# A change to a kernel

A Trainium2 kernel in raw Bass. Each change is traced through the code before it is run; then its result is given, and at the end why.

## The inputs

From the reference program:

~~~python
D_MODEL = 1024
BATCH = 1
SEQ = 512
DEPTH = 1
CHUNK = 64
Q_BLOCK = 128
EPS = 1e-6
H_A = 4
DH_A = 64
W_A = H_A * 2 * DH_A
H_B = 8
DH_B = 64
W_B = H_B * DH_B
H_I = 4
D_I = 64
TOPK_MAX = 256
N_MEM = 256
H_X = 4
DH_X = D_MODEL // H_X
N_GROUPS = 4
EXP_PER_GROUP = 8
N_EXPERTS = N_GROUPS * EXP_PER_GROUP
TOP_K_INNER = 2
D_EXPERT = 512
MOE_BLOCK = 256
IN_WIDTHS = (H_A * 2 * DH_A, H_A * 2 * DH_A, H_A * 2 * DH_A, H_B * DH_B, DH_B, DH_B, H_I * D_I, D_I, H_I)
D_IN = sum(IN_WIDTHS)
IN_SPLITS = tuple(sum(IN_WIDTHS[:i + 1]) for i in range(len(IN_WIDTHS) - 1))
kernel_name = "hybrid_diff_dsa_hiermoe_block"
_drawn_inputs = setup_inputs
def setup_inputs(seed: int = 0) -> dict:
    key = jax.random.key(seed)
    ks = jax.random.split(key, 32)
    def nrm(k, shape, scale):
        return jax.random.normal(k, shape, jnp.float32) * scale
    def gain(k, shape):
        return 1.0 + 0.02 * jax.random.normal(k, shape, jnp.float32)
    L, D = DEPTH, D_MODEL
    return {
        "x": nrm(ks[0], (BATCH, SEQ, D), 1.0),
        "mem": nrm(ks[1], (BATCH, N_MEM, D), 1.0),
        "mix_norm": gain(ks[2], (L, D)),
        "w_in": nrm(ks[3], (L, D, D_IN), D ** -0.5),
        "lam_q1": nrm(ks[4], (L, DH_A), 0.1),
        "lam_k1": nrm(ks[5], (L, DH_A), 0.1),
        "lam_q2": nrm(ks[6], (L, DH_A), 0.1),
        "lam_k2": nrm(ks[7], (L, DH_A), 0.1),
        "diff_subln": gain(ks[8], (L, 2 * DH_A)),
        "w_branch_a": nrm(ks[9], (L, W_A, D), W_A ** -0.5),
        "w_branch_b": nrm(ks[10], (L, W_B, D), W_B ** -0.5),
        "w_gate": nrm(ks[11], (L, D, 2 * D), D ** -0.5),
        "b_gate": nrm(ks[12], (L, 2 * D), 0.02),
        "w_out": nrm(ks[13], (L, D, D), D ** -0.5),
        "cross_norm": gain(ks[14], (L, D)),
        "mem_norm": gain(ks[15], (L, D)),
        "w_cq": nrm(ks[16], (L, D, D), D ** -0.5),
        "w_ckv": nrm(ks[17], (L, D, 2 * D), D ** -0.5),
        "w_co": nrm(ks[18], (L, D, D), D ** -0.5),
        "ffn_norm": gain(ks[19], (L, D)),
        "w_group": nrm(ks[20], (L, D, N_GROUPS), D ** -0.5),
        "b_group": nrm(ks[21], (L, N_GROUPS), 0.01),
        "w_router": nrm(ks[22], (L, D, N_EXPERTS), D ** -0.5),
        "b_router": nrm(ks[23], (L, N_EXPERTS), 0.01),
        "w1": nrm(ks[24], (L, N_EXPERTS, D, D_EXPERT), D ** -0.5),
        "w3": nrm(ks[25], (L, N_EXPERTS, D, D_EXPERT), D ** -0.5),
        "w2": nrm(ks[26], (L, N_EXPERTS, D_EXPERT, D), D_EXPERT ** -0.5),
        "final_norm": gain(ks[27], (D,)),
    }
def setup_inputs(seed=0):
    import zlib
    import numpy as np
    out = dict(_drawn_inputs(seed))
    spreads = {}
    factors = {'lam_q2': 2.759,
     'b_gate': 4.429,
     'cross_norm': 6.169,
     'mem_norm': 8.0,
     'b_group': 56.736,
     'b_router': 33.808,
     'final_norm': 9.706,
     'ffn_norm': 8.0}
    for name, (base, spread) in spreads.items():
        noise = np.random.default_rng([zlib.crc32(name.encode()), seed]).standard_normal(out[name].shape)
        drawn = base * np.exp(spread * noise) if base else spread * noise
        out[name] = __import__('jax').numpy.asarray(drawn.astype(out[name].dtype))
    for name, factor in factors.items():
        out[name] = (out[name] * factor).astype(out[name].dtype)
    return out
~~~

## The kernel

This version passes the check below. Parts that the changes do not touch are left out, as marked.

~~~python
# ... lines 1 to 3 stand in the diff
EPS = 1e-6
D = 1024
SEQ = 512
P = 128
KT = D // P
TT = SEQ // P
CHUNK = 64
H_A, DH_A = 4, 64
H_B, DH_B = 8, 64
H_I, D_I = 4, 64
K_SEL = min(256, SEQ // 4)
N_MEM = 256
# ... lines 16 to 19 left out
NE = NG * EPG
DE = 512
BLK = 64
TOPK = 2
# ... lines 24 to 26 left out
NOQ = NQ - NE // 2
# ... lines 28 to 35 left out
def build(nc, x, mem, mix_norm, w_in, lam_q1, lam_k1, lam_q2, lam_k2, diff_subln, w_branch_a, w_branch_b,
# ... lines 37 to 45 left out
    def at(name, shape, dtype, start, offset=0):
        return nc.alloc_sbuf_tensor_at(name, shape, dtype, offset=start + offset)
    KB = 1024
    R_RAW = region(48 * KB)
    R_W = region(32 * KB)
    R_A = region(32 * KB)
    R_B = region(32 * KB)
    R_C = region(41 * KB)
    R_H = region(16 * KB)
    R_S = region(8 * KB - 1200)
    WORK1, DIST, ZERO = R_S, R_S + KB, R_S + 3 * KB
    small_at = [4 * KB]
    WCH = 2048
# ... lines 59 to 62 left out
    E_SLOTS = [R_A, R_RAW + 32 * KB, R_B, R_RAW, R_RAW + 16 * KB, R_W + 16 * KB * CO_PART, R_W + 16 * KB * (1 - CO_PART), R_B + 16 * KB, R_A + 16 * KB]
    NS = len(E_SLOTS)
    eraw = [at(f"eraw{s}", [P, 2 * WCH], f32, a) for s, a in enumerate(E_SLOTS)]
# ... lines 66 to 71 left out
    xf = at("xf", [P, TT, D], f32, R_A, 16 * KB)
# ... lines 73 to 100 left out
    gain_o = at("gain_o", [P, D], f32, R_C, 4 * KB)
    RT = 1988
    rt = at("rt", [P, RT], f32, R_C, 8 * KB)
    NW = 64
# ... lines 105 to 115 left out
    XT = [at(f"XT{b}", [P, KT, P], f32, R_C, (24, 8)[b] * KB) for b in (0, 1)]
    sg = at("sg", [P, DE], f32, R_C, 20 * KB)
    Hs = at("Hs", [P, DE], f32, R_C, 22 * KB)
    HT = at("HT", [P, 4, P], f32, R_C, 28 * KB)
    gg = at("gg", [P, DE], f32, R_C, 30 * KB)
# ... lines 121 to 127 stand in the diff
    gg_o = at("gg_o", [P, 4, BLK], f32, R_C, 21 * KB)
    XTo = at("XTo", [P, KT, BLK], f32, R_C, 24 * KB)
# ... lines 130 to 143 left out
    one_lane = at("one_lane", [P, TOPK * TT, P], bf16, R_C, 34 * KB)
    one_pair = at("one_pair", [P, TOPK * TT, NE // 2], f32, R_C, 36 * KB)
    by_p = at("by_p", [P, TOPK * TT, NE // 2], bf16, R_C, 36 * KB + 512)
    by_tile = at("by_tile", [P, TOPK * TT, NE // 2], bf16, R_C, 36 * KB + 768)
    by_gate = [at(f"by_gate{i}", [P, TOPK * TT, NE // 2], bf16, R_C, 37 * KB + 256 * i) for i in range(3)]
# ... lines 149 to 158 left out
    def small(name, shape, dtype=f32):
# ... lines 160 to 164 left out
        assert small_at[0] <= 8 * KB - 1200, small_at
        return t
# ... lines 167 to 172 stand in the diff
    ones_f = at("ones_f", [P, P], f32, ZERO)
    neglam = small("neglam", [P, 4])
    ss = small("ss", [P, 16])
    rs = small("rs", [P, 16])
    nw = small("nw", [P, 16])
    vv = small("vv", [P, 16])
    sqr = small("sqr", [P, 16])
# ... lines 180 to 183 left out
    g12 = small("g12", [P, TOPK, TT])
    slot_f = small("slot_f", [P, TOPK * TT])
    twice = small("twice", [P, TOPK * TT])
    x_at = small("x_at", [P, NE // 2], i32)
    lane_col = small("lane_col", [P, 1])
    pair_slots = small("pair_slots", [P, NE // 2])
    pair_gates = small("pair_gates", [P, NE // 2])
    gate_part = [small(f"gate_part{i}", [P, TOPK * TT], bf16) for i in range(3)]
    gate_rest = small("gate_rest", [P, TOPK * TT])
    lane = small("lane", [P, P])
# ... lines 194 to 226 left out
    xrows = nc.dram_tensor("xrows", (SEQ, D), f32).ap()
    ps = [nc.alloc_psum_tensor(f"ps{b}", [P, 512], f32) for b in range(8)]
# ... lines 229 to 241 left out
        for half in (0, 1):
# ... lines 243 to 269 left out
    for n, (_, parts) in enumerate(chunks):
# ... lines 271 to 273 left out
        ncol, parts = chunks[n]
# ... lines 275 to 277 left out
    UNITS = A_UNITS + B_UNITS
# ... lines 279 to 394 left out
    use, fills = {}, [0]
    def fill(*key):
        use[key] = (fills[0] % 8, fills[0] // 8)
# ... lines 398 to 402 left out
        elif s in use:
            continue
        elif kind in ("cols", "xT", "mT", "cT", "fm", "vbwi", "vbwiT", "index", "yT", "rank", "x_at", "av"):
# ... lines 406 to 411 left out
        elif s in (("part", 0), ("part", TT - 1)):
# ... lines 413 to 422 left out
        elif kind in ("merge_a", "merge_b"):
            fill("merge", *s[1:], "ab".index(kind[-1]))
        elif kind in ("cscore", "ctr", "cav"):
            for m in (0, 1):
                fill(*s, m)
    bank_uses = [max([n + 1 for b, n in use.values() if b == bank] or [0]) for bank in range(8)]
    sem = nc.alloc_semaphore
# ... lines 430 to 436 stand in the diff
    const_done, keys_copied = sem("const_done"), sem("keys_copied")
    lam_sum, lam_exp = sem("lam_sum"), sem("lam_exp")
    router_scaled, h2_rooted = sem("router_scaled"), sem("h2_rooted")
    n_sum, n_mean, n_root, n_out = (sem(n) for n in ("norm_sum", "norm_mean", "norm_root", "norm_out"))
# ... lines 441 to 450 left out
    blk_loaded, xt_done, xt_kept, e_wused = sem("blk_loaded"), sem("xt_done"), sem("xt_kept"), sem("e_wused")
    sg_done, gg_done, h_done, turned, ht_kept = sem("sg_done"), sem("gg_done"), sem("h_done"), sem("turned"), sem("ht_kept")
    y_half, yh_kept, yl_kept, s_done = sem("y_half"), sem("yh_kept"), sem("yl_kept"), sem("s_done")
    comb_made, comb_added = sem("comb_made"), sem("comb_added")
    over_loaded, over_pe, over_act, over_dve = (sem(f"over_{n}") for n in ("loaded", "pe", "act", "dve"))
    xf_pooled = sem('xf_pooled')
    xf_stored, x_tab, x_found = sem("xf_stored"), sem("x_tab"), sem("x_found")
    diag_made, rows_made, gate_tab, gates_found = sem("diag_made"), sem("rows_made"), sem("gate_tab"), sem("gates_found")
    rows_spread = sem("rows_spread")
    cleared = sem("cleared")
    over_seen, over_clear, over_tab, over_chain = sem("over_seen"), sem("over_clear"), sem("over_tab"), sem("over_chain")
# ... lines 462 to 468 stand in the diff
    for name, tiles in (("x", TT), ("ya", 1), ("mem", MT), ("h1", TT), ("h2", TT), ("out", TT)):
        NORM_NO[name] = roots[0] + 1
        roots[0] += {"x": TT // 2, "h2": TT, "out": TT // 2}.get(name, 1)
        NORMS[name] = tiles
        OUT_UPTO[name] = sum(NORMS.values())
        SUM_UPTO[name] = sum(n for a, n in NORMS.items() if a != "ya")
# ... lines 475 to 480 left out
    halves = [s[1] for s in steps if s[0] == "tm" and s[3] == 0]
# ... lines 482 to 490 left out
        elif n in CH_BR:
# ... lines 492 to 497 left out
    NPAIR = NE // 2
    SEQ_W = []
    for p in range(NPAIR + 1):
        for q, c in ((p, 0), (p, 1), (p - 1, 4), (p - 1, 5), (p, 2), (p, 3)):
            if 0 <= q < NPAIR:
                SEQ_W += [(2 * q, c), (2 * q + 1, c)]
# ... lines 504 to 534 stand in the diff
    def comb_bank(p, j):
# ... lines 536 to 543 stand in the diff
    w2v_last = w2[0].rearrange("e (k p) n -> e p k n", p=P)
    def expert_src(e, c, n):
        v = (w1v, w3v, w2v)[c // 2]
        if c >= 4 and isinstance(e, int) and e // 2 == NPAIR - 1:
            v = w2v_last
        rows = 4 if c < 4 else 2
        k = slice(rows * (c % 2), rows * (c % 2 + n))
        if isinstance(e, int):
            return v[e, :, k]
        return v[bass.ds(e, 1), :, k].rearrange("e p k n -> (e p) k n")
    def row_tile(kk):
# ... lines 555 to 560 stand in the diff
    with block:
        @block.sync
        def _(sp):
            sp.dma_start(crows[0:8, :], mix_norm[0].rearrange("(k p) -> k p", p=P)).then_inc(in_loaded, 16)
# ... lines 565 to 571 left out
            def load_chunk(n):
                if n >= RING:
                    sp.wait_ge(w_lo, n - RING + 1)
                ncol, parts = chunks[n]
# ... lines 576 to 588 stand in the diff
                    sp.wait_ge(bank_full[b], n + 1)
                    sp.dma_start(gain_x[:, :], ffn_norm[0].rearrange("(p k) -> p k", k=KT)).then_inc(gain_loaded, 16)
                    sp.dma_start(gain_o[:, :], final_norm.partition_broadcast(P)).then_inc(gain_loaded, 16)
                    sp.dma_start(wr[:, :, 0:NG], w_group[0].rearrange("(k p) n -> p k n", p=P)).then_inc(gain_loaded, 16)
# ... lines 593 to 607 left out
            for n, places in ((3, (0, 1)), (4, (2,))):
                sp.wait_ge(w_lo, [c for c in range(NCH) if c % RING in places][-1] + 1)
                load_place(n)
            sp.wait_ge(*used_when(CH_CO[1]))
# ... lines 612 to 626 stand in the diff
                with sp.Fori(NE, n_over + NE) as i:
                    e = sp.value_load(over_i[0:1, bass.ds(i - (NE - 1), 1)], min_val=0, max_val=NE - 1)
                    sp.wait_ge(e_wused, len(SEQ_W))
# ... lines 630 to 636 stand in the diff
        @block.gpsimd
        def _(pool):
            links = [0]
            def link(ins):
                links[0] += 1
                ins.then_inc(pool_chain, 1)
                pool.wait_ge(pool_chain, links[0])
# ... lines 644 to 663 left out
            pool.wait_ge(bank_full[b], n + 1)
            link(pool.memset(wr[:, :, NG + NE:], 0.0))
            link(pool.memset(ones[:, :], 2.0))
            link(pool.affine_select(out=tri[:, :], in_=ones[:, :], compare_op=ALU.is_gt, fill=0.0,
# ... lines 668 to 686 stand in the diff
            take_pair(1)
            for p in range(2, NPAIR):
# ... lines 689 to 692 left out
            with pool.If(n_over > 0):
                with pool.Fori(NE, n_over + NE) as i:
                    pool.wait_ge(over_found, i - (NE - 1))
                    pool.sem_inc(over_seen, 1)
                    pool.memset(blk[0:BLK, :], 0.0).then_inc(over_clear, 1)
                    pool.wait_ge(over_clear, i - (NE - 1))
                    pool.sem_inc(over_seen, 1)
# ... lines 700 to 708 stand in the diff
                b, n = use[key]
                act.wait_ge(bank_full[b], n + 1)
# ... lines 711 to 716 left out
            def root(name, c, step=0):
                act.wait_ge(n_mean, NORM_NO[name] + step)
                act.activation(sqr[:, c], vv[:, c], ACT.Sqrt).then_inc(n_root, 1)
            def norm(name):
                src = {"x": xrow, "mem": mrow}.get(name, h)
# ... lines 722 to 742 left out
            for s in steps:
# ... lines 744 to 755 left out
                elif kind == "co":
                    t = s[1]
                    if t == 0:
                        act.activation(sqr[:, 15:16], ident[:, 0:1], ACT.Sqrt)
                        act.wait_ge(const_done, 2)
                        act.activation(odd_b[:, :, :], odd_e[:, :].unsqueeze(1).to_broadcast([P, TT, NE]), ACT.Copy,
                                       scale=0.5 / P).then_inc(odd_spread, 1)
# ... lines 763 to 769 left out
                elif s == ("partout", 0):
                    c = slice(0, P * (TT - 1))
                    act.activation(log_part[:, c], tile_of(*s)[:, c], ACT.Copy).then_inc(freed(*s), 1)
                elif kind == "hx":
# ... lines 774 to 780 stand in the diff
                    act.wait_ge(n_sum, SUM_UPTO["h1"] - TT + t)
                    for n in CH_WO:
                        copied("tm", n, t)
                    act.activation(junk_raw[:, :], h[:, t, :], ACT.Square, accum_out=ss[:, t:t + 1]).then_inc(n_sum, 1)
# ... lines 785 to 940 left out
            def rows_kept(p):
                if p == 0:
                    act.wait_ge(x_halves, 1)
                else:
                    act.wait_ge(xt_done, p + 1)
                if p >= 2:
                    act.wait_ge(e_wused, both_used(p - 2, 3))
# ... lines 948 to 956 stand in the diff
                    act.wait_ge(e_wused, both_used(p - 1, 5))
                act.activation(HT[:, :, :], ps[3][:, :].rearrange("p (f n) -> p f n", n=P), ACT.Copy).then_inc(ht_kept, 1)
# ... lines 959 to 965 left out
            def output(p):
                if p:
                    act.wait_ge(comb_made, NC * p)
                for n in (0, 1):
                    if n == 0:
                        act.wait_ge(y_half, p + 1)
                    else:
# ... lines 973 to 978 stand in the diff
                act.wait_ge(e_wused, both_used(p, 1))
# ... lines 980 to 982 left out
                if p:
# ... lines 984 to 994 stand in the diff
            output(NPAIR - 1)
# ... lines 996 to 1012 left out
            act.activation(sqr[:, 15:16], ident[:, 0:1], ACT.Sqrt)
            for t in range(TT):
# ... lines 1015 to 1024 stand in the diff
            def link(ins):
                links[0] += 1
                ins.then_inc(dve_chain, 1)
                dve.wait_ge(dve_chain, links[0])
# ... lines 1029 to 1037 left out
            def inverse_root(name, n, c, step=0):
                v, r, w = vv[:, c], rs[:, c], nw[:, c]
                if name != "x" and step == 0:
                    dve.wait_ge(n_out, OUT_UPTO[name] - NORMS[name])
                dve.tensor_scalar(v, ss[:, c], 1.0 / n, EPS, ALU.mult, ALU.add).then_inc(n_mean, 1)
                dve.wait_ge(n_root, NORM_NO[name] + step)
                link(dve.reciprocal(r, sqr[:, c]))
                link(dve.tensor_tensor(w, r, r, ALU.mult))
                link(dve.tensor_tensor(w, w, v, ALU.mult))
                link(dve.tensor_scalar(w, w, -0.5, 1.5, ALU.mult, ALU.add))
                link(dve.tensor_tensor(r, r, w, ALU.mult))
# ... lines 1049 to 1273 left out
                p = tile_of("logits", half)
# ... lines 1275 to 1305 left out
            def pair_hots(one_pair, values):
                for v, col in values:
                    if col is None:
                        ins = dve.tensor_scalar(v[:, :, :], one_pair[:, :, :], p_col[:, 0:1], None, ALU.mult)
                    else:
                        ins = dve.tensor_tensor(v[:, :, :], one_pair[:, :, :],
                                                col[:, :].unsqueeze(2).to_broadcast(one_pair.shape), ALU.mult)
                return ins
# ... lines 1314 to 1322 left out
                                   tile_of("rank")[:, 0:TT * NE].unsqueeze(1).to_broadcast(by_choice), ALU.mult))
            link(dve.tensor_reduce(twice[:, :], rank_of[:, :, :], AX.X, ALU.add))
            for k in range(TOPK):
                wide = [P, TT, P]
                c = slice(TT * k, TT * (k + 1))
                dve.tensor_tensor(one_lane[:, c, :], lane2[:, :].unsqueeze(1).to_broadcast(wide),
                                  twice[:, c].unsqueeze(2).to_broadcast(wide), ALU.is_equal).then_inc(x_tab, 1)
            dve.wait_ge(route_exp, 2)
            link(dve.tensor_reduce(r_gsum, r_gexp, AX.X, ALU.add))
            link(dve.scalar_tensor_tensor(r_gsum, r_e2, 1.0, r_gsum, ALU.add, ALU.mult))
# ... lines 1333 to 1338 stand in the diff
                              ALU.subtract).then_inc(freed("rank"), 1)
            copied("rank")
            counts = r_rank[:, TT, :]
            wide = [P, SEQ // BLK - 1, NE]
# ... lines 1343 to 1348 left out
            rank = r_rank[:, 0:TT, :]
# ... lines 1350 to 1353 left out
            oh_k = r_oh2.rearrange("p (k t) e -> p k (t e)", k=TOPK)
            link(dve.scalar_tensor_tensor(oh_k, oh_k, 0.5,
# ... lines 1356 to 1364 stand in the diff
                                       r_iota[:, 0:MAX_OVER].unsqueeze(2).to_broadcast(wide), ALU.is_le))
                link(dve.tensor_reduce(r_list[:, 1:], r_cmp, AX.X, ALU.add))
# ... lines 1367 to 1379 stand in the diff
                    dve.wait_ge(e_wused, both_used(p - 2, 3))
# ... lines 1381 to 1386 stand in the diff
                dve.scalar_tensor_tensor(S[:, :], slot_row[:, 1, :], slots, S[:, :].bitcast(f32),
                                         ALU.is_equal, ALU.add).then_inc(s_done, 1)
# ... lines 1389 to 1402 left out
            def body(p):
# ... lines 1404 to 1409 left out
                if p:
                    add_half(p - 1, 0)
                    if p + 1 < NPAIR:
                        add_half(p - 1, 1)
# ... lines 1414 to 1419 stand in the diff
                                             ALU.mult, ALU.mult).then_inc(h_done, 1)
                else:
                    for half, bank in enumerate(U_BANK):
# ... lines 1423 to 1427 left out
                        dve.scalar_tensor_tensor(Hs[:, c], gg[:, c], pair_gates[:, p:p + 1], ps[bank][:, 0:DE // 2],
                                                 ALU.mult, ALU.mult).then_inc(h_done, 1)
                if p == NPAIR - 1:
                    add_half(p - 1, 1)
                owned(p)
# ... lines 1433 to 1442 stand in the diff
            rest(NPAIR - 1)
            with dve.If(n_over > 0):
# ... lines 1445 to 1452 left out
                wide = [P, TOPK * TT, NOQ]
# ... lines 1454 to 1464 left out
                with dve.Fori(NE, n_over + NE) as i:
# ... lines 1466 to 1485 left out
                    for (t, n), bank in zip(LAST_COMB, LAST_BANK):
                        v = h[:, t, 512 * n:512 * n + 512]
# ... lines 1488 to 1503 stand in the diff
                b, n = use[key]
                if n:
# ... lines 1506 to 1519 left out
            def pair_table(o, one_lane, lanes, values):
                for j in range(TOPK * TT):
                    for v in values:
# ... lines 1523 to 1529 stand in the diff
            for s in steps:
                kind = s[0]
# ... lines 1532 to 1801 left out
                elif kind == "x_at":
                    o = opened(*s)
                    pe.wait_ge(pairs_known, 2)
                    for j in range(TOPK * TT):
                        pe.wait_ge(x_tab, 1 + j // TT)
                        for v in (by_p, by_tile):
# ... lines 1808 to 1848 stand in the diff
                            elif kk == KT - 1 and m:
                                ins.then_inc(u_half, 1)
            def turn_last(half):
                p = NPAIR - 1
                pe.wait_ge(h_done, p + half + 1)
                for ff in (2 * half, 2 * half + 1):
                    ins = pe.transpose(ps[U_BANK[half]][:, P * (ff % 2):P * (ff % 2) + P], Hs[:, hidden_tile(ff, p)], ident[:, :])
# ... lines 1856 to 1879 stand in the diff
                        if (n, f) == (1, 1):
                            ins.then_inc(e_wused, 1)
# ... lines 1882 to 1886 left out
            def combine_half(p, half):
                pe.wait_ge(s_done, 2 * p + 2)
                pe.wait_ge(yl_kept, 2 * p + 2)
                for j in range(NC // 2 * half, NC // 2 * (half + 1)):
                    if half and comb_bank(p, j) == COMB_BANK[j]:
                        pe.wait_ge(comb_added, NC * p + j - NC // 2 + 1)
# ... lines 1893 to 1899 stand in the diff
                    up(p, 0, (2, 3))
                    up(p, 1)
# ... lines 1902 to 1929 stand in the diff
                    pe.wait_ge(gg_done, p + 1)
                    combine_half(p - 1, 1)
# ... lines 1932 to 1944 stand in the diff
            n_over = pe.value_load(over_i[0:1, 0:1], min_val=0, max_val=MAX_OVER)
            down(NPAIR - 1, 4)
# ... lines 1947 to 2010 left out
~~~

## The check

Each version is built for the chip and then run in the instruction-level simulator with its race detector on. The run must end, and the outputs must be finite and agree with the reference within bounds. A version can fail by a data race, a semaphore race, a deadlock, NaN or inf, wrong values, a read of memory that it has not written, or a refusal by the build. The simulator fills memory that was never written with NaN and refuses most reads of bytes that still belong to an earlier tile.

## Change 1, to the kernel above

~~~diff
--- before.py
+++ after.py
@@ -1,3 +1,4 @@
+import collections
 import math
 import concourse.bass as bass
 from concourse import mybir
@@ -121,7 +122,8 @@
     Yh = at("Yh", [P, D], f32r, R_C)
     Yl = at("Yl", [P, D], f32r, R_C, 32 * KB)
     S = at("S", [P, SEQ], f32r, R_C, 39 * KB)
-    diag = at("diag", [P, TOPK * TT, P], f32, R_C)
+    diag = [at(f"diag{k}", [P, TT, P], f32, R_C, (38, 22)[k] * KB) for k in range(TOPK)]
+    spare = [at(f"spare{k}", [P, 512], f32, R_C, (28, 32, 0, 2)[k] * KB) for k in range(4)]
     slot_row = at("slot_row", [P, TOPK, SEQ], f32, R_C, 12 * KB)
     junk_t = at("junk_t", [P, D], f32, R_C, 8 * KB)
     sg_o = at("sg_o", [P, 4, BLK], f32, R_C, 20 * KB)
@@ -167,6 +169,7 @@
     work = [None, at("work1", [P, 256], f32, WORK1), at("work2", [P, 384], f32, R_RAW, 44 * KB),
             at("work3", [P, 512], f32, R_RAW, 46 * KB)]
     dist = at("dist", [P, SEQ], f32, DIST)
+    mark = at("mark", [P, 1], f32, WORK1)
     ident = small("ident", [P, P])
     cols = small("cols", [P, 49])
     wi = small("wi", [P, TT, H_I])
@@ -430,7 +433,8 @@
     bank_full = [sem(f"bank_full{b}") for b in range(8)]
     bank_free = [sem(f"bank_free{b}") for b in range(8)]
     raw_loaded = [sem(f"raw_loaded{s}") for s in range(RING)]
-    e_loaded = [sem(f"e_loaded{s}") for s in range(NS)]
+    e_loaded = [[sem(f"e_loaded{s}_{half}") for half in (0, 1)] for s in range(NS)]
+    spare_loaded, rows_used, gather_begun = sem("spare_loaded"), sem("rows_used"), sem("gather_begun")
     w_hi, w_lo, half_used = sem("w_hi"), sem("w_lo"), sem("half_used")
     in_loaded, mem_loaded, h_loaded, gain_loaded = (sem(n) for n in ("in_loaded", "mem_loaded", "h_loaded", "gain_loaded"))
     x_loaded = [sem(f"x_loaded{t}") for t in range(TT)]
@@ -462,7 +466,7 @@
     over_found, over_x, over_link = sem("over_found"), sem("over_x"), sem("over_link")
     over_read = sem("over_read")
     odd_spread, pairs_known, x_halves, x_firsts = (sem(n) for n in ("odd_spread", "pairs_known", "x_halves", "x_firsts"))
-    u_half, out_by_root, out_rooted, out_done = (sem(n) for n in ("u_half", "out_by_root", "out_rooted", "out_done"))
+    u_half, gain_halved, out_done = (sem(n) for n in ("u_half", "gain_halved", "out_done"))
     out_scaled = [sem(f"out_scaled{t}") for t in range(TT)]
     NORMS, SUM_UPTO, OUT_UPTO, NORM_NO = {}, {}, {}, {}
     roots = [0]
@@ -504,31 +508,22 @@
     W_AT = {ec: n for n, ec in enumerate(SEQ_W)}
     def both_used(p, c):
         return W_AT[2 * p + 1, c] + 1
-    HALVED = [(0, 0), (0, 1), (0, 2), (1, 0), (1, 1)] + [(p, m) for p in (NPAIR - 2, NPAIR - 1) for m in range(3)]
-    LOADS, PLACE, LAST_OF = [], {}, {}
-    took = [0]
-    def take_place(parts):
-        slot = took[0] % NS
-        took[0] += 1
-        for e, c, n, start in parts:
-            free_at = max([LAST_OF.get((slot, start + WCH * i), 0) for i in range(n)])
-            LOADS.append((slot, start, e, c, n, free_at))
-        upto = 16 * sum(load[0] == slot for load in LOADS)
-        for e, c, n, start in parts:
-            for i in range(n):
-                PLACE[e, c + i] = slot, start + WCH * i, upto
-        last = max(W_AT[e, c + n - 1] for e, c, n, _ in parts)
-        for i in (0, 1):
-            LAST_OF[slot, WCH * i] = last + 1
-    for e, c in SEQ_W:
-        if e % 2 or c % 2:
+    SPARE_AT = 8
+    FIRST = [n for n in range(2 * NS + 1) if n != SPARE_AT]
+    def place_of(n):
+        at_ = n - (n > SPARE_AT)
+        return at_ // 2 % NS, at_ % 2
+    def free_at(n):
+        before = n - 2 * NS
+        return before if before <= SPARE_AT else before + 1
+    REFILLED = [2 * NS + 1, 2 * NS + 2]
+    PIECES = {n: [slice(0, 2), slice(2, 4)] for n in REFILLED}
+    PLACE, dmas = {}, collections.Counter()
+    for n, ec in enumerate(SEQ_W):
+        if n == SPARE_AT:
             continue
-        if (e // 2, c // 2) in HALVED:
-            for half in (0, 1):
-                take_place([(e, c + half, 1, 0), (e + 1, c + half, 1, WCH)])
-        else:
-            for m in (0, 1):
-                take_place([(e + m, c, 2, 0)])
+        dmas[place_of(n)] += len(PIECES.get(n, (None,)))
+        PLACE[ec] = *place_of(n), 16 * dmas[place_of(n)]
     COMB = [(t, n) for t in range(TT) for n in (0, 1)]
     NC = len(COMB)
     COMB_BANK = [(6, 3, 4, 5)[i % 4] for i in range(NC)]
@@ -536,8 +531,9 @@
         return (6, 3, 7, 1)[j % 4] if p == NPAIR - 2 and j >= NC // 2 else COMB_BANK[j]
     LAST_COMB = [(0, 0), (1, 0), (0, 1), (1, 1), (2, 0), (2, 1), (3, 0), (3, 1)]
     U_BANK = [2, 0]
-    OUT_ACT = 1
     LAST_BANK = [6, 3, 1, 2, 0, 7, 4, 5]
+    IDLE_BANK = [b for b in range(8) if b not in [use[k][0] for k in (("logits", 0), ("logits", 1), ("rank",), ("x_at",))]][0]
+    GATE_BANK = 4 if IDLE_BANK != 4 else 5
     w1v = w1[0].rearrange("e (p k) n -> e p k n", k=8)
     w3v = w3[0].rearrange("e (p k) n -> e p k n", k=8)
     w2v = w2[0].rearrange("e (p k) n -> e p k n", k=4)
@@ -555,6 +551,11 @@
         return slice(kk, D, 8)
     def hidden_tile(ff, p=0):
         return slice(P * ff, P * ff + P) if p == NPAIR - 1 else slice(ff, DE, 4)
+    def unit_rows(e, c, k):
+        if W_AT[e, c] == SPARE_AT:
+            return spare[k][:, :]
+        slot, half, _ = PLACE[e, c]
+        return eraw[slot][:, WCH * half + 512 * k:WCH * half + 512 * k + 512]
     def place_view(slot, start, c, n):
         return eraw[slot][:, start:start + WCH * n].rearrange("p (k n) -> p k n", n=512 if c < 4 else D)
     block = nc.Block()
@@ -576,13 +577,17 @@
                 dst = raw[n % RING][:, 0:chunk_cols(n)].rearrange("p (k n) -> p k n", n=ncol)
                 for src, k0, k1, c0, nc_ in parts:
                     sp.dma_start(dst[:, k0:k1, c0:c0 + nc_], src).then_inc(raw_loaded[n % RING], 16)
-            def load_expert(n):
-                slot, start, e, c, halves, _ = LOADS[n]
-                sp.dma_start(place_view(slot, start, c, halves), expert_src(e, c, halves)).then_inc(e_loaded[slot], 16)
+            def load_unit(n, rows=None):
+                e, c = SEQ_W[n]
+                slot, half = place_of(n)
+                dst, src = place_view(slot, WCH * half, c, 1), expert_src(e, c, 1)
+                if rows is not None:
+                    dst, src = dst[:, rows], src[:, rows]
+                sp.dma_start(dst, src).then_inc(e_loaded[slot][half], 16)
             def load_place(slot):
-                for n in range(2 * slot, 2 * slot + 2):
-                    assert LOADS[n][0] == slot
-                    load_expert(n)
+                for n in FIRST[2 * slot:2 * slot + 2]:
+                    assert place_of(n)[0] == slot
+                    load_unit(n)
             for s in steps:
                 if s == ("norm", "h2"):
                     b, n = use[LAST_CAV]
@@ -612,15 +617,27 @@
             load_place(5)
             b, n = use["tm", CH_CO[1], TT - 1]
             sp.wait_ge(bank_full[b], n + 1)
-            for n in range(6, NS - 1):
-                load_place(n)
-            sp.wait_ge(xf_stored, 8 * TT)
-            sp.wait_ge(xf_pooled, 8 * TT)
-            sp.wait_ge(blk_loaded, 16)
+            load_place(6)
+            sp.wait_ge(n_out, OUT_UPTO["h1"] + TT)
+            load_place(7)
+            b, n = use["logits", 1]
+            sp.wait_ge(bank_full[b], n + 1)
+            e, c = SEQ_W[SPARE_AT]
+            for k in range(4):
+                sp.dma_start(spare[k][:, :], expert_src(e, c, 1)[:, k]).then_inc(spare_loaded, 16)
+            sp.wait_ge(xf_stored, 16 * (TT - 1))
+            sp.wait_ge(xf_pooled, 16)
+            sp.wait_ge(gather_begun, 1)
             load_place(NS - 1)
-            for n in range(2 * NS, len(LOADS)):
-                sp.wait_ge(e_wused, LOADS[n][-1])
-                load_expert(n)
+            sp.wait_ge(rows_used, 2)
+            for n in REFILLED:
+                load_unit(n, PIECES[n][0])
+            for n in REFILLED:
+                sp.wait_ge(e_wused, free_at(n))
+                load_unit(n, PIECES[n][1])
+            for n in range(REFILLED[-1] + 1, len(SEQ_W)):
+                sp.wait_ge(e_wused, free_at(n))
+                load_unit(n)
             sp.wait_ge(slots_done, 1)
             n_over = sp.value_load(over_i[0:1, 0:1], min_val=0, max_val=MAX_OVER)
             with sp.If(n_over > 0):
@@ -630,7 +647,7 @@
                     sp.wait_ge(over_pe, i * 5 - (NE * 5 - 1))
                     for c in range(6):
                         sp.dma_start(place_view(c // 2, WCH * (c % 2), c, 1), expert_src(e, c, 1)).then_inc(over_loaded, 16)
-            for t in (0, 2, 1, 3):
+            for t in range(TT):
                 sp.wait_ge(out_scaled[t], 1)
                 sp.dma_start(out[0, P * t:P * t + P, :], h[:, t, :]).then_inc(out_done, 16)
             sp.wait_ge(out_done, 16 * TT)
@@ -668,19 +685,20 @@
                                     base=0, pattern=[[1, P]], channel_multiplier=-1))
             pool.iota(rt[:, 64:64 + NE], pattern=[[1, NE]], base=0, channel_multiplier=0,
                       allow_small_or_imprecise_dtypes=True).then_inc(const_done, 1)
-            for t in range(1, TT, 2):
-                pool.wait_ge(n_out, OUT_UPTO["h1"] + t + 1)
-                pool.dma_start(xrows[P * t:P * t + P, :], xf[:, t, :]).then_inc(xf_pooled, 16)
+            pool.wait_ge(n_out, OUT_UPTO["h1"] + 2)
+            pool.dma_start(xrows[P:2 * P, :], xf[:, 1, :]).then_inc(xf_pooled, 16)
             def take_pair(p):
                 pool.memset(blk[:, :], 0.0).then_inc(cleared, 1)
                 pool.wait_ge(cleared, p + 1)
                 if p == 0:
-                    pool.wait_ge(xf_stored, 8 * TT)
-                    pool.wait_ge(xf_pooled, 8 * TT)
+                    pool.wait_ge(xf_stored, 16 * (TT - 1))
+                    pool.wait_ge(xf_pooled, 16)
                     pool.wait_ge(x_found, 1)
                 pool.indirect_dma_start(out=blk[:, :], out_offset=None, in_=xrows,
                                         in_offset=bass.IndirectOffsetOnAxis(ap=x_at[:, p:p + 1], axis=0),
                                         bounds_check=SEQ - 1, oob_is_err=False).then_inc(blk_loaded, 16)
+                if p == 0:
+                    pool.memset(mark[:, :], 0.0).then_inc(gather_begun, 1)
             pool.wait_ge(onehots, 1)
             take_pair(0)
             pool.wait_ge(xt_done, 1)
@@ -700,9 +718,6 @@
                     pool.indirect_dma_start(out=blk[0:BLK, :], out_offset=None, in_=xrows,
                                             in_offset=bass.IndirectOffsetOnAxis(ap=cur_i[:, 0:1], axis=0),
                                             bounds_check=SEQ - 1, oob_is_err=False).then_inc(over_x, 16)
-            pool.wait_ge(out_rooted, 2)
-            pool.wait_ge(out_by_root, 1)
-            pool.tensor_tensor(h[:, OUT_ACT, :], h[:, OUT_ACT, :], gain_o[:, :], ALU.mult).then_inc(out_scaled[OUT_ACT], 1)
         @block.scalar
         def _(act):
             def tile_of(*key):
@@ -774,7 +789,7 @@
                     t = s[1]
                     act.wait_ge(h2_rooted, t + 1)
                     act.activation(xf[:, t, :], h[:, t, :], ACT.Copy, scale=rs[:, t:t + 1]).then_inc(n_out, 1)
-                    if t % 2 == 0:
+                    if t != 1:
                         store_row(t)
                 elif kind == "h1sum":
                     t = s[1]
@@ -948,9 +963,10 @@
                 act.wait_ge(gain_loaded, 16 * 6)
                 for k in range(4):
                     ins = act.activation(XT[p % 2][:, k, :], ps[0][:, P * k:P * k + P], ACT.Copy, scale=gain_x[:, k:k + 1])
-                    if p == 0 and k < 3:
+                    if p == 0:
                         ins.then_inc(x_firsts, 1)
-                ins.then_inc(xt_kept, 1)
+                if p:
+                    ins.then_inc(xt_kept, 1)
             def hidden(p):
                 act.wait_ge(turned, p + 1)
                 if p:
@@ -973,6 +989,7 @@
                         act.wait_ge(e_wused, both_used(p, 5))
                     act.activation(Yh[:, 512 * n:512 * n + 512], ps[4 + n][:, :], ACT.Copy).then_inc(yh_kept, 1)
             rows_kept(0)
+            act.activation(gain_o[:, :], gain_o[:, :], ACT.Copy, scale=-0.5).then_inc(gain_halved, 1)
             for p in range(NPAIR):
                 if p:
                     hidden(p - 1)
@@ -984,11 +1001,12 @@
                     output(p - 1)
                 if p == 0:
                     act.wait_ge(slots_done, 1)
+                if p + 1 < NPAIR:
+                    rows_kept(p + 1)
+                if p == 0:
                     for k, bank in enumerate((3, 6)):
                         act.wait_ge(rows_made, k + 1)
                         act.activation(slot_row[:, k, :], ps[bank][:, :], ACT.Copy).then_inc(rows_spread, 1)
-                if p + 1 < NPAIR:
-                    rows_kept(p + 1)
             n_over = act.value_load(over_i[0:1, 0:1], min_val=0, max_val=MAX_OVER)
             last_hidden(0)
             last_hidden(1)
@@ -1015,10 +1033,8 @@
                 act.wait_ge(comb_added, NC * (NPAIR - 1) + LAST_COMB.index((t, 1)) + 1)
                 act.wait_ge(n_sum, SUM_UPTO["h2"] + t)
                 act.activation(junk_t[:, :], h[:, t, :], ACT.Square, accum_out=ss[:, t:t + 1]).then_inc(n_sum, 1)
-                if t % 2 == 1:
-                    root("out", slice(t - 1, t + 1), t // 2)
-            act.wait_ge(out_rooted, 1)
-            act.activation(h[:, OUT_ACT, :], h[:, OUT_ACT, :], ACT.Copy, scale=rs[:, OUT_ACT:OUT_ACT + 1]).then_inc(out_by_root, 1)
+                if t >= 2:
+                    root("out", slice(2 * t - 4, 2 * t - 2), t - 2)
         @block.vector
         def _(dve):
             links = [0]
@@ -1333,6 +1349,13 @@
             link(dve.reciprocal(g12[:, 0, :], r_gsum))
             link(dve.tensor_tensor(g12[:, 1, :], g12[:, 0, :], r_e2, ALU.mult))
             dve.tensor_scalar(x_at[:, :], tile_of("x_at")[:, 0:NE // 2], float(NONE_AT), None, ALU.add).then_inc(x_found, 1)
+            gate_of = g12[:, :, :].rearrange("p k t -> p (k t)")
+            link(dve.tensor_copy(gate_part[0][:, :], gate_of))
+            link(dve.tensor_tensor(gate_rest[:, :], gate_of, gate_part[0][:, :], ALU.subtract))
+            link(dve.tensor_copy(gate_part[1][:, :], gate_rest[:, :]))
+            link(dve.tensor_tensor(gate_rest[:, :], gate_rest[:, :], gate_part[1][:, :], ALU.subtract))
+            link(dve.tensor_copy(gate_part[2][:, :], gate_rest[:, :]))
+            pair_hots(one_pair, list(zip(by_gate, gate_part))).then_inc(gate_tab, 1)
             p = tile_of("rank")[:, 0:(TT + 1) * NE].rearrange("p (t e) -> p t e", e=NE)
             dve.tensor_copy(r_rank[:, TT, :], p[:, TT, :])
             dve.tensor_tensor(r_rank[:, 0:TT, :], p[:, 0:TT, :], odd_e[:, :].unsqueeze(1).to_broadcast([P, TT, NE]),
@@ -1356,9 +1379,10 @@
                                           r_tmp.rearrange("p t e -> p (t e)").unsqueeze(1).to_broadcast([P, TOPK, TT * NE]),
                                           ALU.mult, ALU.mult))
             link(dve.tensor_reduce(slot_f[:, :], r_oh2, AX.X, ALU.add))
-            wide = [P, TOPK * TT, P]
-            dve.tensor_tensor(diag[:, :, :], ident[:, :].unsqueeze(1).to_broadcast(wide),
-                              slot_f[:, :].unsqueeze(2).to_broadcast(wide), ALU.mult).then_inc(diag_made, 1)
+            wide = [P, TT, P]
+            for k in range(TOPK):
+                dve.tensor_tensor(diag[k][:, :, :], ident[:, :].unsqueeze(1).to_broadcast(wide),
+                                  slot_f[:, TT * k:TT * (k + 1)].unsqueeze(2).to_broadcast(wide), ALU.mult).then_inc(diag_made, 1)
             def rest_of_tables():
                 wide = [P, MAX_OVER, NE]
                 link(dve.tensor_tensor(r_cmp, r_end.unsqueeze(1).to_broadcast(wide),
@@ -1367,13 +1391,6 @@
                 link(dve.tensor_scalar(r_list[:, 1:], r_list[:, 1:], float(NE - 1), None, ALU.min))
                 link(dve.tensor_copy(r_list[:, 0:1], r_end[:, NE - 1:NE]))
                 dve.tensor_copy(over_i[:, :], r_list).then_inc(slots_done, 1)
-                gate_of = g12[:, :, :].rearrange("p k t -> p (k t)")
-                link(dve.tensor_copy(gate_part[0][:, :], gate_of))
-                link(dve.tensor_tensor(gate_rest[:, :], gate_of, gate_part[0][:, :], ALU.subtract))
-                link(dve.tensor_copy(gate_part[1][:, :], gate_rest[:, :]))
-                link(dve.tensor_tensor(gate_rest[:, :], gate_rest[:, :], gate_part[1][:, :], ALU.subtract))
-                link(dve.tensor_copy(gate_part[2][:, :], gate_rest[:, :]))
-                pair_hots(one_pair, list(zip(by_gate, gate_part))).then_inc(gate_tab, 1)
             def rows_kept(p):
                 dve.wait_ge(xt_done, p + 1)
                 if p >= 2:
@@ -1381,6 +1398,8 @@
                 dve.tensor_tensor(XT[p % 2][:, 4:8, :], ps[7][:, :].rearrange("p (k n) -> p k n", n=P),
                                   gain_x[:, 4:8].unsqueeze(2).to_broadcast([P, 4, P]), ALU.mult).then_inc(xt_kept, 1)
             def owned(p):
+                if p == 0:
+                    dve.wait_ge(rows_spread, TOPK)
                 slots = pair_slots[:, p:p + 1]
                 dve.tensor_scalar(S[:, :], slot_row[:, 0, :], slots, None, ALU.is_equal).then_inc(s_done, 1)
                 dve.wait_ge(s_done, 2 * p + 1)
@@ -1414,6 +1433,8 @@
                 dve.wait_ge(gg_done, p + 1)
                 if p:
                     dve.wait_ge(turned, p)
+                else:
+                    dve.wait_ge(rows_made, TOPK)
                 if p < NPAIR - 1:
                     dve.wait_ge(e_wused, both_used(p, 3))
                     dve.scalar_tensor_tensor(Hs[:, :], gg[:, :], pair_gates[:, p:p + 1], ps[2][:, :],
@@ -1433,10 +1454,9 @@
             rows_kept(0)
             rest_of_tables()
             dve.wait_ge(gates_found, 1)
-            dve.tensor_copy(pair_gates[:, :], ps[4][:, 0:NE // 2])
-            link(dve.tensor_copy(lane_col[:, :], ps[4][:, NE // 2:NE // 2 + 1]))
+            dve.tensor_copy(pair_gates[:, :], ps[GATE_BANK][:, 0:NE // 2])
+            link(dve.tensor_copy(lane_col[:, :], ps[GATE_BANK][:, NE // 2:NE // 2 + 1]))
             link(dve.tensor_scalar(pair_slots[:, :], pairs[:, 0:NE // 2], lane_col[:, 0:1], None, ALU.add))
-            dve.wait_ge(rows_spread, TOPK)
             for p in range(NPAIR):
                 body(p)
             n_over = dve.value_load(over_i[0:1, 0:1], min_val=0, max_val=MAX_OVER)
@@ -1488,16 +1508,34 @@
                         ins = dve.tensor_tensor(v, ps[bank][:, :], v, ALU.add)
                     ins.then_inc(over_dve, 1)
                     dve.wait_ge(over_dve, i * 4 - (NE * 4 - 4))
+            def mean(step):
+                c = slice(2 * step, 2 * step + 2)
+                dve.wait_ge(n_sum, SUM_UPTO["h2"] + 2 * step + 2)
+                dve.tensor_scalar(vv[:, c], ss[:, c], 1.0 / D, EPS, ALU.mult, ALU.add).then_inc(n_mean, 1)
+            def minus_two_roots(step):
+                c = slice(2 * step, 2 * step + 2)
+                r, w = rs[:, c], nw[:, c]
+                dve.wait_ge(n_mean, NORM_NO["out"] + step)
+                dve.wait_ge(n_root, NORM_NO["out"] + step)
+                link(dve.reciprocal(r, sqr[:, c]))
+                link(dve.tensor_tensor(w, r, r, ALU.mult))
+                link(dve.tensor_tensor(w, w, vv[:, c], ALU.mult))
+                link(dve.scalar_tensor_tensor(r, w, -3.0, r, ALU.add, ALU.mult))
+            def scaled(t):
+                dve.scalar_tensor_tensor(h[:, t, :], h[:, t, :], rs[:, t:t + 1], gain_o[:, :],
+                                         ALU.mult, ALU.mult).then_inc(out_scaled[t], 1)
             for j in range(NC):
                 add_one(NC * (NPAIR - 1) + j, *LAST_COMB[j], LAST_BANK[j])
-            for step in (0, 1):
-                dve.wait_ge(n_sum, SUM_UPTO["h2"] + 2 * step + 2)
-                inverse_root("out", D, slice(2 * step, 2 * step + 2), step)
-                dve.sem_inc(out_rooted, 1)
-                for t in (2 * step, 2 * step + 1):
-                    if t != OUT_ACT:
-                        dve.scalar_tensor_tensor(h[:, t, :], h[:, t, :], rs[:, t:t + 1], gain_o[:, :],
-                                                 ALU.mult, ALU.mult).then_inc(out_scaled[t], 1)
+                if j == NC - 2:
+                    mean(0)
+            dve.wait_ge(gain_halved, 1)
+            minus_two_roots(0)
+            scaled(0)
+            mean(1)
+            scaled(1)
+            minus_two_roots(1)
+            scaled(2)
+            scaled(3)
         @block.tensor
         def _(pe):
             def opened(*key):
@@ -1523,7 +1561,6 @@
                         ins = pe.matmul(o, one_lane[:, j, lanes], v[:, j, :], start=(j == 0 and v is values[0]),
                                         stop=(j == TOPK * TT - 1 and v is values[-1]))
                 return ins
-            IDLE_BANK = [b for b in range(8) if b not in [use[k][0] for k in (("logits", 0), ("logits", 1), ("rank",), ("x_at",))]][0]
             def stay_awake(n):
                 for _ in range(n):
                     pe.matmul(ps[IDLE_BANK][:, 0:256], ident[:, :], gain_o[:, 0:256], start=True, stop=True)
@@ -1808,41 +1845,46 @@
                             ins = pe.matmul(o[:, 0:NE // 2], one_lane[:, j, :], v[:, j, :], start=(j == 0 and v is by_p),
                                             stop=(j == TOPK * TT - 1 and v is by_tile))
                     ins.then_inc(full(*s), 1)
-                    stay_awake(9)
+                    stay_awake(3)
             def transpose_rows(p):
                 pe.wait_ge(blk_loaded, 16 * (p + 1))
                 if p:
-                    pe.wait_ge(xt_kept, 2 * p)
+                    pe.wait_ge(xt_kept, 2 * p - 1)
                 for k in range(KT):
                     ins = pe.transpose(ps[7 * (k // 4)][:, P * (k % 4):P * (k % 4) + P], blk[:, row_tile(k)], ident[:, :])
                     if p == 0 and k == KT // 2 - 1:
                         ins.then_inc(x_halves, 1)
                 ins.then_inc(xt_done, 1)
+            def loaded(p, c):
+                for e in (2 * p, 2 * p + 1):
+                    if W_AT[e, c] == SPARE_AT:
+                        pe.wait_ge(spare_loaded, 64)
+                    else:
+                        slot, half, upto = PLACE[e, c]
+                        pe.wait_ge(e_loaded[slot][half], upto)
             def up(p, c, ks=range(4)):
-                at_ = [PLACE[2 * p + m, c] for m in (0, 1)]
-                for slot, _, upto in at_:
-                    pe.wait_ge(e_loaded[slot], upto)
+                loaded(p, c)
                 for k in ks:
                     kk = 4 * (c % 2) + k
-                    for m, (slot, first, _) in enumerate(at_):
+                    for m in (0, 1):
                         rows = slice(BLK * m, BLK * m + BLK)
-                        ins = pe.matmul(ps[1 + c // 2][rows, :], XT[p % 2][:, kk, rows], eraw[slot][:, first + 512 * k:first + 512 * k + 512],
+                        ins = pe.matmul(ps[1 + c // 2][rows, :], XT[p % 2][:, kk, rows], unit_rows(2 * p + m, c, k),
                                         start=(kk == 0), stop=(kk == KT - 1))
                         if k == 3:
                             ins.then_inc(e_wused, 1)
+                        elif (p, c, k) == (0, 0, 1):
+                            ins.then_inc(rows_used, 1)
             def last_up(c):
                 p = NPAIR - 1
-                at_ = [PLACE[2 * p + m, c] for m in (0, 1)]
-                for slot, _, upto in at_:
-                    pe.wait_ge(e_loaded[slot], upto)
+                loaded(p, c)
                 for half in (0, 1):
                     h0 = DE // 2 * half
                     for k in range(4):
                         kk = 4 * (c % 2) + k
-                        for m, (slot, first, _) in enumerate(at_):
+                        for m in (0, 1):
                             rows = slice(BLK * m, BLK * m + BLK)
                             ins = pe.matmul(ps[U_BANK[half]][rows, 0:DE // 2], XT[p % 2][:, kk, rows],
-                                            eraw[slot][:, first + 512 * k + h0:first + 512 * k + h0 + DE // 2],
+                                            unit_rows(2 * p + m, c, k)[:, h0:h0 + DE // 2],
                                             start=(kk == 0), stop=(kk == KT - 1))
                             if k == 3 and half:
                                 ins.then_inc(e_wused, 1)
@@ -1856,24 +1898,23 @@
                 ins.then_inc(turned, 1)
             def turn_hidden(p):
                 pe.wait_ge(h_done, p + 1)
-                if 0 < p < NPAIR - 1:
+                if p == 0:
+                    pe.wait_ge(rows_spread, 1)
+                elif p < NPAIR - 1:
                     pe.wait_ge(comb_added, NC * p)
                 for ff in range(4):
                     ins = pe.transpose(ps[3][:, P * ff:P * ff + P], Hs[:, hidden_tile(ff)], ident[:, :])
                 ins.then_inc(turned, 1)
             def down(p, c):
-                at_ = [PLACE[2 * p + m, c] for m in (0, 1)]
-                for slot, _, upto in at_:
-                    pe.wait_ge(e_loaded[slot], upto)
+                loaded(p, c)
                 pe.wait_ge(ht_kept, p + 2 if (p, c) == (NPAIR - 1, 5) else p + 1)
                 if c == 4 and p:
                     pe.wait_ge(comb_added, NC * p if p < NPAIR - 1 else NC * p - NC // 2)
                 for n, f in [(0, 0), (1, 0), (0, 1), (1, 1)] if c == 4 else [(0, 0), (0, 1), (1, 0), (1, 1)]:
                     ff = 2 * (c - 4) + f
-                    for m, (slot, first, _) in enumerate(at_):
+                    for m in (0, 1):
                         rows = slice(BLK * m, BLK * m + BLK)
-                        ins = pe.matmul(ps[4 + n][rows, :], HT[:, ff, rows],
-                                        eraw[slot][:, first + D * f + 512 * n:first + D * f + 512 * n + 512],
+                        ins = pe.matmul(ps[4 + n][rows, :], HT[:, ff, rows], unit_rows(2 * p + m, c, 2 * f + n),
                                         start=(ff == 0), stop=(ff == 3))
                         if (n, ff, m) == (0, 3, 1):
                             ins.then_inc(y_half, 1)
@@ -1893,7 +1934,7 @@
                     combine(*COMB[j], comb_bank(p, j))
             def body(p):
                 if p:
-                    pe.wait_ge(xt_kept, 2 * p + 2)
+                    pe.wait_ge(xt_kept, 2 * p + 1)
                     pe.wait_ge(gg_done, p)
                     up(p, 0, (0, 1))
                     turn_hidden(p - 1)
@@ -1902,28 +1943,25 @@
                     down(p - 1, 4)
                     down(p - 1, 5)
                 else:
-                    for k in range(3):
+                    for k in range(4):
                         pe.wait_ge(x_firsts, k + 1)
                         up(p, 0, (k,))
-                    pe.wait_ge(xt_kept, 2)
-                    up(p, 0, (3,))
-                    up(p, 1)
-                    pe.wait_ge(gate_tab, 1)
-                    pair_table(ps[4][:, 0:NE // 2], one_lane, slice(0, P), by_gate)
-                    pe.matmul(ps[4][:, NE // 2:NE // 2 + 1], lane[:, :], ident[:, 0:1], start=True, stop=True).then_inc(gates_found, 1)
-                    pe.wait_ge(diag_made, 1)
+                    pe.wait_ge(xt_kept, 1)
+                    for c in (1, 2, 3):
+                        up(p, c)
+                    transpose_rows(p + 1)
                     for k, bank in enumerate((3, 6)):
-                        pe.matmul(ps[bank][:, :], ones_f[:, :], diag[:, TT * k:TT * (k + 1), :], start=True, stop=True).then_inc(rows_made, 1)
+                        pe.wait_ge(diag_made, k + 1)
+                        pe.matmul(ps[bank][:, :], ones_f[:, :], diag[k][:, :, :], start=True, stop=True).then_inc(rows_made, 1)
+                    return
                 if p + 1 < NPAIR:
                     transpose_rows(p + 1)
-                if p:
-                    pe.wait_ge(h_done, p)
+                pe.wait_ge(h_done, p)
                 if p < NPAIR - 1:
                     up(p, 2)
                 else:
                     last_up(2)
-                if p:
-                    combine_half(p - 1, 0)
+                combine_half(p - 1, 0)
                 if p == NPAIR - 1:
                     last_up(3)
                     turn_last(0)
@@ -1932,13 +1970,17 @@
                     turn_last(1)
                     return
                 up(p, 3, (0, 1))
-                if p:
-                    combine_half(p - 1, 1)
+                combine_half(p - 1, 1)
                 up(p, 3, (2, 3))
             for b in range(8):
                 if bank_uses[b] and b != use["x_at",][0]:
                     pe.wait_ge(bank_free[b], bank_uses[b])
             pe.wait_ge(x_found, 1)
+            pe.wait_ge(gate_tab, 1)
+            o = ps[GATE_BANK]
+            pair_table(o[:, 0:NE // 2], one_lane, slice(0, P), by_gate)
+            pe.matmul(o[:, NE // 2:NE // 2 + 1], lane[:, :], ident[:, 0:1], start=True, stop=True).then_inc(gates_found, 1)
+            stay_awake(2)
             transpose_rows(0)
             for p in range(NPAIR):
                 body(p)
~~~

### Trace

1. The hunks in order.
- `collections` is imported.
- `diag` splits into two 2 KB tiles at R_C+38 KB and +22 KB. `spare[0..3]` (2 KB each) go at +28, +32, +0 and +2 KB. `mark` sits at WORK1.
- `e_loaded` becomes one semaphore per slot half. `spare_loaded`, `rows_used`, `gather_begun` and `gain_halved` are new; `out_by_root` and `out_rooted` go.
- `LOADS` is replaced by `place_of`, `free_at`, `REFILLED` and `PIECES`. `GATE_BANK` and `unit_rows` are new, and `IDLE_BANK` moves.
- SP gets a new load order, spare loads and split refills.
- Pool stores only row tile 1, adds the `mark` memset and drops its final multiply.
- ACT stores tiles 0, 2, 3; `x_firsts` rises to 4; `xt_kept` loses one increment at p=0; `gain_o` is scaled by -0.5; `rows_kept(1)` moves before `slot_row`; roots come at t=2, 3.
- DVE builds the gate table earlier and splits `diag`. It gains `rows_made` and `rows_spread` waits and a new tail.
- PE moves the gate table before `transpose_rows(0)`, reorders `body(0)`, and changes the `xt_kept` counts.

2. Unit numbering. `SEQ_W` starts (0,0),(1,0),(0,1),(1,1),(0,2),(1,2),(0,3),(1,3), then n=8 is (2,0), 9 is (3,0), 12-15 are pair 0's c=4,5, 16-19 are pair 1's c=2,3, and 20 is (4,0). `FIRST` is 0..18 without 8: 18 units for 9 slots of two halves. Units 9 and 10 get at_ 8 and 9, slot 4; unit 18 gets at_ 17, slot 8 half 1. The assertion in `load_place` holds.

3. Does `free_at` name the right previous holder? n=19: at_ 18, slot 0 half 0, held by unit 0; `free_at` = 1. n=20: unit 1, 2. n=26: at_ 25, previous at_ 7 = unit 7, and before=8 returns 8. n=27: previous at_ 8 = unit 9; before=9 returns 10. PE increments `e_wused` in `SEQ_W` order: `body(0)` runs c=0..3, then `body(1)` runs up 0, 1, down(0,4), down(0,5), up 2, 3. The counts are exact.

4. Split refills. Units 19 and 20 first load rows 0:2 after `rows_used >= 2`, incremented by `(p, c, k) == (0, 0, 1)` for both m. Matmuls complete in program order (the Trainium skill on TensorE), so k=0 and k=1 of units 0 and 1 are read. The remaining rows wait for `e_wused` 1 and 2. The semaphore goes 16, then +32, and PLACE gives 48, the full sum, so it cannot pass on partial completions of the two DMAs in flight. Could the repeated wait for 16 at k=2, 3 be met wrongly? It was already met at k=0, before the refill could issue. Closed.

5. Spare lifetime at its end. Unit 8 is expert 2, c=0, read in `up(1, 0, ...)`; `spare_loaded >= 64` covers four DMAs. HT (+28 KB) overlaps spare[0]; `hidden(0)` waits `turned >= 1`, which follows `up(1,0,(0,1))`. Yl (+32 KB) overlaps spare[1] and Yh (+0..4 KB) overlaps spare[2], spare[3]; Yh waits `y_half`, after `down(0, ·)` and so after `up(1,0,(2,3))`. Yl follows the output too. `gg` at 30-32 KB touches none; `gain_o` at 4-8 KB and `one_lane` at 34-36 KB touch none.

6. Spare at its start: SP waits for the last logits matmul. The tenants of these ranges among the left-out declarations are not shown; old `diag` used +0..4 KB only slightly later. No fault is shown, but this is unconfirmed.

7. New `diag`. diag[0] spans 38-40 KB: `by_gate` ends at 37.75 KB. S at 39-41 KB overlaps; `owned(0)` now waits `rows_spread >= 2`, after both matmuls. diag[1] spans 22-24 KB, the same as Hs; DVE waits `rows_made >= TOPK` before writing Hs for p=0. XT[0] begins at 24 KB. `sg` ends at 22 KB. PE waits `diag_made >= k + 1`. Closed by those lines.

8. XT[1] (8-12 KB) overlaps `rt` (8 to about 15.8 KB). Moving `rows_kept(1)` ahead of `slot_row` keeps it behind `act.wait_ge(slots_done, 1)`, which follows DVE's list work.

9. `xt_kept`: p=0 gives 1, each later p gives 2, so the total after p is 2p+1. `body(p)` waits 2p+1; `transpose_rows(p)` waits 2p-1. For p=1 that is 1, DVE's read of bank 7 only. Is ACT's read of bank 0 covered? Yes: `body(0)` waits `x_firsts` up to 4 before. Nor can ACT's first `xt_kept` meet the wait for 1, since `rows_kept(1)` needs `xt_done >= 2`.

10. Banks in `body(0)`. Rows tables go to 3 and 6. `turn_hidden(0)` overwrites 3 after `rows_spread >= 1`, whose first increment is the bank 3 copy. Bank 6 is reused by combine of pair 0 behind `s_done >= 2`, itself behind `rows_spread` 2. Bank 2 for pair 1 waits `h_done >= 1`. Bank 1 waits `gg_done >= 1`.

11. `GATE_BANK` is 4 or 5, differing from `IDLE_BANK`. PE writes it after all `bank_free` waits and `x_found`, covering the x_at bank. DVE's read precedes `h_done` 1, which `down(0,4)` needs through `turned` and `ht_kept`. `transpose_rows(0)` uses 0 and 7. `g12[:,1]` is linked before `gate_of` is read, and `gate_tab` precedes the rank release on DVE, which needs nothing from PE's new wait.

12. Cycle check around pair 0. PE runs c=0..3, transposes pair 1 (blk_loaded 32 needs only `xt_done` 1 and Pool), then makes rows. ACT waits `slots_done`, `xt_done` 2, `rows_made`. DVE gets `gates_found` early, then `gg_done`, `rows_made`, then `rows_spread`. `h_done` 1 precedes no PE step of `body(0)`. No cycle shows, wherever DVE's hidden `rows_kept(1)` sits, since PE's transposes do not wait on it.

13. SP slot 8 overlaps `xf`. Stores 0, 2, 3 by ACT give 48 = 16*(TT-1), and Pool's gives 16. Both are waited for in full. `gather_begun` only paces: the gather reads `xrows`. The `mark` memset follows Pool's `x_found` wait; no later WORK1 user is printed. `load_place(7)` waits `n_out` OUT_UPTO["h1"]+4, reached by the four xf activations.

14. `gain_o` is scaled in place. PE's `stay_awake` reads it, but its last printed call precedes `transpose_rows(0)`, and ACT has waited `x_halves` and `gain_loaded` 96. DVE waits `gain_halved`.

15. Tail. `mean(0)` comes after seven adds; ACT needs 3, 4, 6 adds for t=0, 1, 2, then `root` step 0 waits for it. t=3 needs the eighth add, which DVE issues without waiting for ACT. `mean(1)` waits for four sums. Does the dropped `n_out` wait expose `rs`? Later ACT sums are waited for, behind the xf reads. Values: w = r²v, r becomes (w-3)r = -2·r(1.5-0.5w); times -0.5 gives the old result. The `vv` read is behind the `n_mean` wait, and the last link covers `rs`. `h` is rewritten only after ACT's squares. `out_scaled[1]` now comes from DVE, once.

16. `unit_rows(..., 2 * f + n)` gives 512(2f+n) = D·f + 512n, as before; spare pieces are `[P,512]` of row k. Shapes and dtypes match.

17. No fault was found. The riskiest access is the spare load in R_C, closed at its end by `turned` and `y_half`, with its start resting on the logits `bank_full` wait and declarations not printed. The forecast is a pass.

Verdict before the run: it passes the check (chance of passing: 79 in 100).

### Result

The version passed the check.

## Why change 1 passed

A near version failed with a data race:

~~~text
PsumBankConflict: PSUM bank conflict (core 0): PE WRITE(ps3) and the earlier Activation READ(ps3) both use PSUM bank 3, partitions 0-31, and nothing orders them: the earlier instruction is Activation instruction #448 and engine PE is only synchronized with Activation instructions through #447.
Prior Instruction I-1924 : ACT Activation wait:S[rows_made]>=1 out=[dt.float32@slot_row_129_set:[[1024, 128], [1, 512]]] in=[dt.float32@ps3_set:[[512, 128], [1, 512]], 0, 1, 0] func=ActivationFunctionType.Copy  update:S[rows_spread]++1
[cut]
~~~

From that version to this one:

~~~diff
--- before.py
+++ after.py
@@ -1899,5 +1899,7 @@
             def turn_hidden(p):
                 pe.wait_ge(h_done, p + 1)
-                if 0 < p < NPAIR - 1:
+                if p == 0:
+                    pe.wait_ge(rows_spread, 1)
+                elif p < NPAIR - 1:
                     pe.wait_ge(comb_added, NC * p)
                 for ff in range(4):
~~~

The tightest place is PSUM bank 3. In `body(0)` PE fills it with `ones_f` times `diag[0]`, and ACT copies it into `slot_row`. PE then overwrites it in `turn_hidden(0)`. The change weakened the old order in two ways. `rows_kept(p + 1)` now stands before the `slot_row` copies on ACT. DVE's `dve.wait_ge(rows_spread, TOPK)` moved from before its loop into `owned(0)`, which follows the `h_done` increment.

So `h_done` 1 now implies `rows_made`, not that the copy has finished. PE's `xt_kept` wait for 3 covers only ACT's work before the copy. The near version's message shows this gap: PE writes ps3 while synchronized with Activation only through #447. The unordered read is #448, I-1924, the copy that updates `rows_spread`. That #447 is the last activation of `rows_kept(1)` is likely, from the printed order.

The differing lines, `if p == 0: pe.wait_ge(rows_spread, 1)`, make PE wait for that copy's own completion increment. In the kernel before the change, DVE's `rows_spread` wait preceded `body(0)`, so `h_done` carried the order. The rule comes from the message: two engines on one bank and the same partitions need an order. The Trainium skill's PSUM page states the same hazard per bank and quadrant.

On a chip. No chip run of this version is shown, and a pass in the simulator leaves that open.

The trace in hindsight. The forecast was right. Step 10 decided it: it names the `rows_spread >= 1` wait before bank 3 is overwritten, though not why `h_done` no longer suffices. Step 15 is false in "which DVE issues without waiting for ACT": `mean(0)` runs after the seventh add and waits `n_sum` for two ACT sums before the eighth. No cycle follows, since those sums need only 3 and 4 adds. Step 6 rested on left-out declarations and step 13 on unprinted users of WORK1; the pass settles both for the simulator only.

To carry over. When a wait on a copy's completion moves later on one engine, or that copy moves behind another increment, recheck every engine that reused the copied PSUM bank through the old chain, and look for a wait on the copy's own increment.
